# A change to a kernel

A Trainium2 kernel in raw Bass. Each change is traced through the code before it is run; then its result is given, and at the end why.

## The inputs

From the reference program:

~~~python
D_MODEL = 1024
BATCH = 1
SEQ = 512
DEPTH = 1
N_HEADS = 8
HEAD_DIM = 64
N_KV_GROUPS = 2
HEADS_PER_GROUP = N_HEADS // N_KV_GROUPS
ATTN_WIDTH = N_HEADS * HEAD_DIM
KV_WIDTH = N_KV_GROUPS * HEAD_DIM
CMP_BLOCK = 32
CMP_STRIDE = 16
CMP_HIDDEN = 128
SEL_BLOCK = 64
SEL_TOP = 16
WINDOW = 512
Q_CHUNK = 64
FORCE_BONUS = 1.0e4
NEG_INF = -1.0e30
CONV_CH = 512
CONV_WIDTH = 31
FFN_DIM = 2816
FFN_CONV_WIDTH = 3
NORM_EPS = 1e-6
IN_SIZES = (ATTN_WIDTH, KV_WIDTH, KV_WIDTH, KV_WIDTH, KV_WIDTH, KV_WIDTH, KV_WIDTH,
            3 * N_HEADS, 2 * CONV_CH, 2 * D_MODEL)
N_IN = sum(IN_SIZES)
MIX_WIDTH = D_MODEL
ATTN_HEAD_DIM = 64
ATTN_WIDTH_2 = MIX_WIDTH // 2
ATTN_HEADS = ATTN_WIDTH_2 // ATTN_HEAD_DIM
ATTN_KV_HEADS = ATTN_HEADS // 4
ATTN_KV_WIDTH = ATTN_KV_HEADS * ATTN_HEAD_DIM
WINDOW_2 = 128
ATTN_BLOCK = 128
HGRN_KEY_DIM = 128
HGRN_WIDTH = MIX_WIDTH - ATTN_WIDTH_2
HGRN_HEADS = HGRN_WIDTH // HGRN_KEY_DIM
HGRN_VAL_DIM = HGRN_WIDTH // HGRN_HEADS
N_MOD = 6
def setup_inputs(seed=0):
    out = dict(first_inputs(seed))
    for name, value in second_inputs(seed + 1).items():
        if name != "x":
            out[name + "_2"] = value
    return out
def setup_inputs(seed=0):
    import zlib
    import numpy as np
    out = dict(_drawn_inputs(seed))
    spreads = {}
    factors = {'cmp_pe_k': 8.0,
     'cmp_pe_v': 2.763,
     'conv_dw_b': 3.592,
     'conv_ln_g': 2.725,
     'conv_ln_b': 7.485,
     'ffn_dw_b': 3.975,
     'mix_norm_g_2': 4.079,
     'b_in_2': 3.925,
     'attn_sinks_2': 64.0,
     'attn_out_g_2': 23.265,
     'hgrn_lb_logits_2': 8.0,
     'hgrn_out_g_2': 7.863,
     'ffn_norm_g_2': 3.659,
     'conv_b_2': 26.377}
    for name, (base, spread) in spreads.items():
        noise = np.random.default_rng([zlib.crc32(name.encode()), seed]).standard_normal(out[name].shape)
        drawn = base * np.exp(spread * noise) if base else spread * noise
        out[name] = __import__('jax').numpy.asarray(drawn.astype(out[name].dtype))
    for name, factor in factors.items():
        out[name] = (out[name] * factor).astype(out[name].dtype)
    return out
~~~

## The kernel

This version passes the check below. Parts that the changes do not touch are left out, as marked.

~~~python
import numpy as np
import concourse.bass as bass
from concourse import mybir
from contextlib import ExitStack
F32 = mybir.dt.float32
F32R = mybir.dt.float32r
I32 = mybir.dt.int32
U8 = mybir.dt.uint8
ALU = mybir.AluOpType
ACT = mybir.ActivationFunctionType
AX = mybir.AxisListType
P = 128
D = 1024
T = 512
KD = D // P
QT = T // P
HEADS = 8
DH = 64
PAIRS = HEADS // 2
CMP_BLOCK, CMP_STRIDE = 32, 16
# ... lines 21 to 27 left out
MASKED = 1.0e30
EPS = 1e-6
SLOPES = [2.0 ** -(h + 1) for h in range(HEADS)]
SCALE = DH ** -0.5
HG = 4
NMOD = 6
LEVELS = [1, 2, 4, 8, 16, 32, 64]
S_CMP, S_Q, S_K, S_V, S_U, S_MERGE = 0, 2, 6, 8, 10, 18
S_ATTN, S_CONV, S_OUT, S_UP, S_DOWN = 34, 42, 50, 58, 102
S_FH, S_QH, S_IH, S_Q2, S_KV2, S_GH = 126, 130, 134, 138, 142, 144
# ... lines 38 to 40 left out
ALL = LEVELS + [128, 256]
GELU_C = 0.7978845608028654
# ... lines 43 to 48 stand in the diff
V_BANK = [2, 4, 2, 4, 5]
OFF_AT = {(0, 1): 0, (2, 3): 128, (0, 2): 256, (0, 3): 384, (1, 2): 512, (1, 3): 640}
EARLY_CHUNKS = S_GH - S_Q2
def chunk_at(j):
    return j + EARLY_CHUNKS if 0 <= j < len(CHUNKS) - EARLY_CHUNKS else None
def off_chunk_at(j):
    c = chunk_at(j)
    return c if c is not None and c >= N_SEL else None
def av_at(j):
    return (j - 20) // 3 if j >= 20 and (j - 20) % 3 == 0 and (j - 20) // 3 < HG else None
def gh_at(j):
    return (j - 19) // 3 if j >= 19 and (j - 19) % 3 == 0 and (j - 19) // 3 < HG else None
def small_rows():
# ... lines 62 to 67 left out
    at, where = 0, {}
# ... lines 69 to 72 left out
def evacuations():
    bank, freed = {}, {}
# ... lines 75 to 77 left out
        freed[s] = (who, count[who])
# ... lines 79 to 109 left out
def build(nc, a, out):
    where, n_small = small_rows()
    BANK, FREED = evacuations()
    NSM = (n_small + P - 1) // P
    ctx = ExitStack()
    with ctx:
        base = (nc.sbuf_base + 63) // 64 * 64
        end = nc.sbuf_usable_end
        offset = [base]
        def sb(name, shape, dtype=F32, at=None):
            size = int(np.prod(shape[1:])) * (1 if dtype == U8 else 4)
            if at is None:
                at = offset[0]
                offset[0] += (size + 31) // 32 * 32
            assert at + size <= end, (name, at, size, end)
            return nc.alloc_sbuf_tensor_at(name, list(shape), dtype, offset=at)
        def sem(name):
            return nc.alloc_semaphore(name)
# ... lines 128 to 135 left out
        ones = sb("ones", [P, P])
# ... lines 137 to 140 left out
        hn = sb("hn", [P, 2, T])
# ... lines 142 to 147 left out
        eps_t = sb("eps_t", [P, 1])
        scratch = sb("scratch", [P, 1])
# ... lines 150 to 194 left out
        ada = [sb(f"ada{n}", [P, KD, P], at=ada_at + 4096 * n) for n in range(2)]
        ada_sum = [sb(f"ada_sum{n}", [P, P], at=ada_at + 8192 + 512 * n) for n in range(2)]
        ua = sq
        uv = hn
# ... lines 199 to 203 left out
        hq = sb("hq", [P, HG, T])
        hk = sb("hk", [P, HG, T])
        f_at = offset[0]
        hf = sb("hf", [P, HG, T])
# ... lines 208 to 214 stand in the diff
        off = sb("off", [P, HG, 768])
        mask = sb("mask", [P, len(LEVELS), DH], U8)
        eye8 = sb("eye8", [P, P], U8)
# ... lines 218 to 224 stand in the diff
        ps = [nc.alloc_psum_tensor(f"ps{i}", [P, 512], F32) for i in range(8)]
        raw_in = [sem(f"raw_in{i}") for i in range(2)]
        hi_done, lo_done, tile_done = sem("hi_done"), sem("lo_done"), sem("tile_done")
        freed = {"act": sem("freed_by_act"), "dve": sem("freed_by_dve")}
# ... lines 229 to 231 left out
        consts = sem("consts")
# ... lines 233 to 236 left out
        n_lo = [sem("n_lo_even"), sem("n_lo_odd")]
# ... lines 238 to 260 left out
        f_ready, k_scaled, q_scaled, chunk_done, lvl_done, sel_done, off_copied, f_merged, g_merged = (
            sem("f_ready"), sem("k_scaled"), sem("q_scaled"), sem("chunk_done"), sem("lvl_done"),
            sem("sel_done"), sem("off_copied"), sem("f_merged"), sem("g_merged"))
        setup2 = sem("setup2")
# ... lines 265 to 271 left out
            sem("r_norm"), sem("r_hi"), sem("r_lo"), sem("gate2_silu"))
        y_ready, y_turned, stored = sem("y_ready"), sem("y_turned"), sem("stored")
# ... lines 274 to 280 stand in the diff
            at = where[name][0]
            return sm[:, at + i:at + i + n] if isinstance(i, int) else sm[:, bass.ds(i + at, n)]
# ... lines 283 to 286 left out
        def two_columns(w, cols, u, width=P):
            dst = raw[u % 2][:, :].rearrange("p (k n) -> p k n", k=KD)
            return [(dst[:, :, n * width:(n + 1) * width], k_tiles(w, 0, KD, c, width)) for n, c in enumerate(cols)]
        def paired_columns(w, c0, i, u):
            return two_columns(w, [c0 + g * 256 + (i + m) * DH for m in range(2) for g in range(2)], u, DH)
        def paired_rows(w, c0, u, nk_dst=PAIRS, more=None):
            dst = raw[u % 2][:, 0:nk_dst * 256].rearrange("p (k n) -> p k n", k=nk_dst)
            got = [(dst[g * DH:(g + 1) * DH, 0:PAIRS, :],
                    w[g * 256:(g + 1) * 256, c0:c0 + 256].rearrange("(i d) n -> d i n", d=DH)) for g in range(2)]
            if more is not None:
                got.append((dst[:, PAIRS:nk_dst, :], k_tiles(w, PAIRS * P, nk_dst - PAIRS, c0)))
# ... lines 298 to 353 left out
        def wait_bank(eng, s, shift=0):
            prev = max((t for t in range(s) if BANK[t] == BANK[s] and t in FREED), default=None)
            if prev is not None:
                who, n = FREED[prev]
                eng.wait_ge(freed[who], n + shift)
        def x_ready(eng, norm, k):
            if norm == 0:
                eng.wait_ge(x_copied, k + 1)
            else:
                s = {1: S_OUT + k, 4: S_OUT2 + k,
                     2: S_DOWN + k // 2 * 6 + 4 + k % 2, 5: S_DOWN2 + k // 2 * 6 + 4 + k % 2}[norm]
                eng.wait_ge(freed["dve"], FREED[s][1])
        SQ_BASE = {0: 0, 1: 8, 2: 16, 4: 24, 5: 32}
        HN_BASE = {0: 0, 1: 8, 3: 16, 4: 24}
        ROOT = {0: 1, 1: 2, 3: 3, 2: 4, 4: 5, 5: 6}
        def lo_ready(eng, norm, k):
            eng.wait_ge(n_lo[k % 2], (HN_BASE[norm] + k) // 2 + 1)
# ... lines 371 to 373 left out
        def small_dmas(eng, which):
            flat = rows[:, :, :]
            def put(name, rows_ap, c0=0, c1=P, n=None):
                at, n = where[name][0], n or where[name][1]
# ... lines 378 to 397 left out
            for g in range(2):
                put("bq", as_rows(b[:, g * 256:(g + 1) * 256], DH), g * DH, (g + 1) * DH)
                put("attn_out_g_2", as_rows(a["attn_out_g_2"][:, g * 256:(g + 1) * 256], DH), g * DH, (g + 1) * DH)
                put("pe_k", a["cmp_pe_k"][0], g * DH, (g + 1) * DH)
                put("pe_v", a["cmp_pe_v"][0], g * DH, (g + 1) * DH)
        small_total = [0, 0]
        def tables2(pool, link):
            pool.wait_ge(tile_done, S_FH)
            link(pool.memset(dist2[:, :], 0.0))
            link(pool.affine_select(out=dist2[:, :], in_=dist2[:, :], compare_op=ALU.is_ge, fill=MASKED,
                                    base=P, pattern=[[-1, 2 * P]], channel_multiplier=1))
            link(pool.affine_select(out=dist2[:, :], in_=dist2[:, :], compare_op=ALU.is_ge, fill=MASKED,
# ... lines 410 to 415 stand in the diff
                                    pattern=[[-1, P]], channel_multiplier=1))
            link(pool.tensor_copy(eye8[:, :], msk_f[:, :]))
            for n, b in enumerate(LEVELS):
                nb = P // (2 * b)
                v = msk_f[:, 0:DH].rearrange("p (m c) -> p m c", m=nb)
                link(pool.memset(msk_f[:, 0:DH], 1.0))
                link(pool.affine_select(out=v, in_=v, compare_op=ALU.is_ge, fill=0.0, base=0,
                                        pattern=[[-2 * b, nb], [0, b]], channel_multiplier=1))
                link(pool.affine_select(out=v, in_=v, compare_op=ALU.is_ge, fill=0.0, base=b - 1,
                                        pattern=[[2 * b, nb], [0, b]], channel_multiplier=-1))
                link(pool.tensor_copy(mask[:, n, :], msk_f[:, 0:DH]))
            pool.memset(msk_f[:, 0:1], 0.0).then_inc(setup2, 1)
        def pairs_of(x, b):
            return x[:, :, :].rearrange("p h t -> p (h t)").rearrange("p (m e c) -> p m e c", e=2, c=b)
        def hgrn_pool(pool, lo):
# ... lines 431 to 440 stand in the diff
                        pool.wait_ge(f_merged, n)
                    pool.tensor_tensor(g[:, :, 0, :], g[:, :, 0, :],
                                       f[:, :, 1, b - 1:b].to_broadcast([P, HG * T // (2 * b), b]),
# ... lines 444 to 451 left out
            for hd in range(HG):
                pool.wait_ge(av_copied, hd + 1)
                pool.tensor_tensor(hq[:, hd, :], hq[:, hd, :], kd[:, hd, :], ALU.mult).then_inc(r_scaled, 1)
            for hd in range(HG):
                pool.wait_ge(r_hi, hd + 1)
                pool.tensor_tensor(h_lo[:, PAIRS + hd, :], hq[:, hd, :], h_hi[:, PAIRS + hd, :].bitcast(F32),
# ... lines 458 to 462 left out
        def _(sp):
            for t in range(QT):
                sp.dma_start(x_in[:, t, :], a["x"][0, t * P:(t + 1) * P, :]).then_inc(x_loaded, 16)
            def unit(n):
                if n >= 2:
                    sp.wait_ge(lo_done, 2 * n - 2)
                for dst, src in LOADS[n]:
                    sp.dma_start(dst, src).then_inc(raw_in[n % 2], 16)
            unit(0)
            unit(1)
            def ada_load(n, c0=None, count=None):
                if n >= 2:
                    sp.wait_ge(ada_summed, n - 1 if count is None else count)
                sp.dma_start(ada[n % 2][:, :, :],
                             k_tiles(a["ada_w_2"][0], 0, KD, n * P if c0 is None else c0, P)).then_inc(ada_in[n % 2], 16)
            unit(2)
            for n, w in enumerate(("cmp_k_w1", "cmp_v_w1")):
                for g in range(2):
                    sp.dma_start(w1[n][g * DH:(g + 1) * DH, :, :],
                                 a[w][0].rearrange("(i d) n -> d i n", d=DH)).then_inc(w1_loaded, 16)
            for n in range(3, S_OUT // 2 + 1):
                unit(n)
            sp.wait_ge(tile_done, S_CONV)
# ... lines 486 to 530 left out
        def _(pool):
            chain = [0]
            def link(ins):
                chain[0] += 1
                ins.then_inc(pool_chain, 1)
                pool.wait_ge(pool_chain, chain[0])
            link(pool.memset(ident[:, :], 0.0))
            link(pool.affine_select(out=ident[:, :], in_=ident[:, :], compare_op=ALU.not_equal, fill=1.0,
                                    base=0, pattern=[[-1, P]], channel_multiplier=1))
            pool.memset(eps_t[:, :], EPS)
            pool.memset(ones[:, :], 1.0).then_inc(consts, 1)
# ... lines 542 to 545 left out
            link(pool.affine_select(out=dist[:, :], in_=dist[:, :], compare_op=ALU.is_ge, fill=MASKED,
                                    base=T - P, pattern=[[-1, T]], channel_multiplier=1))
# ... lines 548 to 550 left out
            link(pool.affine_select(out=cdist[:, :, :], in_=cdist[:, :, :], compare_op=ALU.is_ge, fill=MASKED,
                                    base=1 - CMP_BLOCK, pattern=cpat, channel_multiplier=1))
            link(pool.memset(cvalid[:, :, :], 1.0))
            pool.affine_select(out=cvalid[:, :, :], in_=cvalid[:, :, :], compare_op=ALU.is_ge, fill=0.0,
                               base=1 - CMP_BLOCK, pattern=cpat, channel_multiplier=1).then_inc(consts, 1)
            pool.memset(z[:, :, 0:PAD], 0.0).then_inc(consts, 1)
            def lo(s, slot=None, count=None):
                pool.wait_ge(hi_done, s + 1 if count is None else count)
# ... lines 559 to 563 left out
            def norm_lo(norm):
                for k in range(1, KD, 2):
                    pool.wait_ge(n_hi, HN_BASE[norm] + k + 1)
                    pool.tensor_tensor(h_lo[:, k, :], hn[:, 1, :], h_hi[:, k, :].bitcast(F32),
                                       ALU.subtract).then_inc(n_lo[1], 1)
# ... lines 569 to 575 left out
                    lo(None, S_UP + j, i * 4 + (S_UP + j + 5))
            for s in range(S_DOWN, S_Q2):
                lo(s)
                if s == S_FH + 3:
                    norm_lo(3)
                    tables2(pool, link)
            hgrn_pool(pool, lo)
            norm_lo(4)
            with pool.Fori(0, FT // 2 - 1) as i:
                for j in range(4):
                    lo(None, S_UP2 + j, i * 4 + (S_UP2 + j + 5))
# ... lines 587 to 589 left out
        def _(act):
            chain = [0]
            def link(ins):
                chain[0] += 1
                ins.then_inc(act_chain, 1)
                act.wait_ge(act_chain, chain[0])
            def hi(s):
# ... lines 597 to 600 left out
                if s >= 4:
                    act.wait_ge(tile_done, s - 3)
                nk = DEPTH_OF[s]
                part = raw[u % 2][:, 0:nk * 256].rearrange("p (k n) -> p k n", k=nk)
                act.activation(w_hi[s % 4][:, 0:nk, :], part[:, :, s % 2 * P:(s % 2 + 1) * P],
                               ACT.Copy).then_inc(hi_done, 1)
# ... lines 607 to 612 stand in the diff
                    act.wait_ge(summed, SQ_BASE[norm] + k - 1)
                act.activation(sq[:, k % 2, :], xT[:, k, :], ACT.Square).then_inc(squared, 1)
            def root(norm):
                act.wait_ge(summed, SQ_BASE[norm] + KD)
                act.activation(rstd[:, :], ps[7][:, :], ACT.Sqrt, scale=1.0 / D, bias=eps_t[:, 0:1]).then_inc(rooted, 1)
            def norm_hi(norm, shift=None):
                for k in range(KD):
                    act.wait_ge(normed, HN_BASE[norm] + k + 1)
                    t = hn[:, k % 2, :]
                    if shift is None:
# ... lines 623 to 625 left out
                    else:
                        act.activation(t, t, ACT.Identity, bias=shift(k)).then_inc(shifted, 1)
                        act.wait_ge(shifted, (HN_BASE[norm] - HN_BASE[3] + k) // 2 + 1)
                        act.activation(h_hi[:, k, :], t, ACT.Copy).then_inc(n_hi, 1)
            small_dmas(act, 0)
            act.dma_start(w2[:, 0, :], a["cmp_k_w2"][0]).then_inc(misc_loaded, 16)
# ... lines 632 to 637 stand in the diff
            for s in range(4):
                hi(s)
# ... lines 640 to 645 left out
            act.wait_ge(consts, 3)
            for h in range(HEADS):
                g, i = divmod(h, PAIRS)
                dst = cbias[:, g * 16:(g + 1) * 16, :].rearrange("p (t i) n -> p t i n", i=PAIRS)[:, :, i, :]
                act.activation(dst, cdist[:, :, :], ACT.Copy, scale=SLOPES[h]).then_inc(cbias_ready, 1)
# ... lines 651 to 663 left out
            act.activation(hn[0:24, 0, :], ps[2][0:24, :], ACT.Sigmoid).then_inc(gate_ready, 1)
# ... lines 665 to 667 left out
            for s in range(S_U, S_MERGE):
# ... lines 669 to 673 left out
                if n % 4 >= 2:
# ... lines 675 to 678 left out
                    if j >= 2:
                        act.wait_ge(freed["dve"], FREED[S_U + (n // 4 - 1) * 4 + n % 2][1])
                    act.wait_ge(tile_done, s + 1)
                    act.activation(sgt[j % 2], ps[BANK[s]][:, :], ACT.Sigmoid).then_inc(freed["act"], 1)
# ... lines 683 to 724 left out
                act.activation(att_hi[:, i, :], qT[:, i, :], ACT.Copy).then_inc(att_hi_done, 1)
            for c in range(2):
# ... lines 727 to 732 stand in the diff
                    act.wait_ge(ln_sqsum, c - 1)
                act.activation(sq[:, c % 2, :], acc[:, c, :], ACT.Square).then_inc(ln_sq, 1)
            hi(S_ATTN + 4)
            act.wait_ge(ln_sqsum, CC)
            act.activation(rstd[:, :], ps[5][:, :], ACT.Sqrt, scale=1.0 / CONV_CH, bias=eps_t[:, 0:1]).then_inc(ln_root, 1)
# ... lines 738 to 746 left out
            for c in range(2, 4):
                x = mg[:, c * 4:(c + 1) * 4, :]
                act.wait_ge(freed["act"], FREED[S_MERGE + 4 * c + 3][1])
                act.activation(x, x, ACT.Sigmoid).then_inc(gate_sig, 1)
            for s in range(S_CONV, S_OUT):
                hi(s + 4)
                m = s - S_CONV
# ... lines 754 to 759 stand in the diff
            norm_hi(1)
            def ffn_act(s0, second):
                wname, bname = ("conv_w_2", "conv_b_2") if second else ("ffn_dw_w", "ffn_dw_b")
                wide = FT if second else 2 * FT
                done0 = FREED[s0][1]
                with act.Fori(0, FT // 2) as i:
                    act.activation(scratch[:, :], eps_t[:, :], ACT.Silu)
                    for j in range(4):
# ... lines 768 to 771 left out
                        act.wait_ge(tile_done, i * 4 + (s - 3))
# ... lines 773 to 775 left out
                        if half == 0 or not second:
                            act.wait_ge(g_lo_done, i * 2 + (second * (FT + 2) + t + 1))
                            act.wait_ge(tile_done, i * 4 + (s0 + j + 1))
# ... lines 779 to 781 left out
                        if half == 1:
                            act.wait_ge(freed["dve"], i * 4 + (done0 + t))
# ... lines 784 to 788 left out
            def act_down(s0, norm):
                for n in range(25):
                    if n >= 5 and n % 6 in (5, 0):
                        k = (n - 5) // 6 * 2 + (n % 6 == 0)
                        square(norm, k)
                        if norm == 2:
                            act.wait_ge(g_lo_done, FT + 2)
                            if k >= 2:
# ... lines 797 to 802 stand in the diff
            act_down(S_DOWN, 2)
            act.wait_ge(mean_ready, 2)
            act.activation(rstd[:, :], rstd[:, :], ACT.Sqrt).then_inc(rooted, 1)
            act.activation(sq[:, 1, :], ps[7][:, :], ACT.Sqrt, scale=1.0 / D, bias=eps_t[:, 0:1]).then_inc(rooted, 1)
# ... lines 807 to 812 left out
            for s in range(S_FH, S_GH):
                hi(s + 4)
                if s < S_QH:
                    evac(s, hf[:, s - S_FH, :], ACT.Sigmoid, bias=col("bfh", s - S_FH))
                elif s < S_IH:
                    evac(s, hq[:, s - S_QH, :], ACT.Silu, bias=col("bqh", s - S_QH))
# ... lines 819 to 826 left out
            for j in range(NI + 2):
# ... lines 828 to 845 left out
                if c is not None:
                    heads, _ = CHUNKS[c][1:]
                    act.wait_ge(chunk_done, c + 1)
                    bank = ps[CHUNK_BANK[c % 2]]
                    if CHUNKS[c][0] == 128:
                        dst = off[:, heads[0]:heads[0] + 2, 0:256]
                        src = bank[:, :].rearrange("p (h n) -> p h n", h=2)
                    else:
                        dst, src = off[:, heads[0], 256:768], bank[:, :]
                    act.activation(dst, src, ACT.Copy).then_inc(off_copied, 1)
                hd = av_at(j - 1)
                if hd is not None:
                    act.wait_ge(av_done, hd + 1)
                    act.activation(hq[:, hd, :], ps[CHUNK_BANK[hd % 2]][:, :], ACT.Copy).then_inc(av_copied, 1)
                    act.wait_ge(av_copied, hd + 1)
                    act.wait_ge(values_turned, HG + 1)
                    if hd >= 2:
                        act.wait_ge(r_sum, hd - 1)
                    act.activation(sq[:, hd % 2, :], hq[:, hd, :], ACT.Square).then_inc(r_sq, 1)
                n = gh_at(j)
                if n is not None:
                    hi(S_GH + n + 4)
                n = gh_at(j - 1)
                if n is not None:
                    act.wait_ge(q_scaled, len(ALL))
                    evac(S_GH + n, hgo[:, n, :], ACT.Identity, bias=col("bgh", n))
                if j >= 2 and (j - 1) % (2 * QT) == 0:
                    i = (j - 1) // (2 * QT) - 1
# ... lines 874 to 879 stand in the diff
                    act.wait_ge(n2_sum, i - 1)
                act.activation(sq[:, i % 2, :], q2T[:, i, :], ACT.Square).then_inc(n2_sq, 1)
            act.wait_ge(n2_sum, PAIRS)
            act.activation(rstd[:, :], ps[7][:, :], ACT.Sqrt, scale=1.0 / CONV_CH, bias=eps_t[:, 0:1]).then_inc(n2_root, 1)
            act.wait_ge(r_inv, 2 * HG)
            act.activation(kd[:, :, :], kd[:, :, :], ACT.Sqrt).then_inc(r_root, 1)
            act.wait_ge(freed["act"], FREED[S_GH + 3][1])
# ... lines 887 to 889 left out
                act.activation(h_hi[:, i, :], q2T[:, i, :], ACT.Copy).then_inc(n2_hi, 1)
            for hd in range(HG):
# ... lines 892 to 897 stand in the diff
            norm_hi(4, lambda k: mod[:, 3 * KD + k:3 * KD + k + 1])
# ... lines 899 to 905 left out
        def _(dve):
            chain = [0]
            def link(ins):
                chain[0] += 1
                ins.then_inc(dve_chain, 1)
                dve.wait_ge(dve_chain, chain[0])
            def norm(n, gain, shift=None, first=None):
# ... lines 913 to 923 left out
                for k in range(KD + 1):
# ... lines 925 to 930 left out
                    if m >= 0 and m % 2 == 0:
# ... lines 932 to 939 left out
                        ins.then_inc(n_lo[0], 1)
# ... lines 941 to 963 left out
            for n in range(2):
                dve.wait_ge(tile_done, n + 1)
# ... lines 966 to 972 left out
                ins.then_inc(freed["dve"], 1)
            dve.wait_ge(hid_done, 1)
            H = lambda n: hc[:, n, :, :, 0:NCMP]
            for g in range(2):
                dve.tensor_copy(hn[0:NCMP, 1, g * 256:(g + 1) * 256], ps[3 + g][0:NCMP, 0:256]).then_inc(hid_rows, 1)
# ... lines 978 to 984 left out
            def glu(n):
                s = S_U + n // 2 * 4 + n % 2
                dve.wait_ge(freed["act"], FREED[s + 2][1])
                dve.tensor_tensor(z[:, n, PAD:PAD + T], ps[BANK[s]][:, :], sgt[n % 2], ALU.mult).then_inc(freed["dve"], 1)
# ... lines 989 to 1124 left out
            for k in range(KD):
                s = S_OUT + k
                dve.wait_ge(tile_done, s + 1)
                dve.tensor_tensor(xT[:, k, :], ps[BANK[s]][:, :], xT[:, k, :], ALU.add).then_inc(freed["dve"], 1)
# ... lines 1129 to 1131 left out
            def ffn_dve(s0, second):
# ... lines 1133 to 1136 left out
                with dve.Fori(0, FT // 2) as i:
                    for j in range(4):
                        half, t = j // 2, j % 2
                        src = ps[BANK[s0 + j]]
                        if half and second:
                            dve.wait_ge(silu_done, i * 2 + (FT + t + 1))
                            dve.wait_ge(tile_done, i * 4 + (s0 + j + 1))
                            dve.tensor_tensor(uv[:, t, :], src[:, :], ua[:, t, :], ALU.mult).then_inc(freed["dve"], 1)
# ... lines 1145 to 1152 left out
                        dve.scalar_tensor_tensor(out=u[:, t, 2:T], in0=src[:, 0:T - 2], scalar=col(wname, m),
                                                 in1=u[:, t, 2:T], op0=ALU.mult, op1=ALU.add).then_inc(freed["dve"], 1)
                        if j == 1 and not second:
                            ada_reduce(ADA_EARLY, i * 16 + 16 * (ADA_EARLY // 2 + 1), i)
                    for t in range(2):
                        if second:
                            dve.wait_ge(freed["dve"], i * 4 + (FREED[s0][1] + 2 + t))
                            dve.sem_inc(prod_done, 1)
                        else:
                            dve.wait_ge(silu_done, i * 2 + (t + 1))
                            dve.wait_ge(freed["dve"], i * 4 + (FREED[s0][1] + 2 + t))
# ... lines 1164 to 1173 left out
            for n in range(24):
                if n % 6 >= 4:
                    k = n // 6 * 2 + n % 2
                    dve.wait_ge(tile_done, S_DOWN + n + 1)
                    dve.tensor_tensor(xT[:, k, :], ps[BANK[S_DOWN + n]][:, :], xT[:, k, :],
                                      ALU.add).then_inc(freed["dve"], 1)
# ... lines 1180 to 1201 left out
            for h in range(HG):
                dve.wait_ge(freed["act"], FREED[S_FH + h][1])
                dve.tensor_scalar(hf[:, h, :], hf[:, h, :], lower[:, 3, h:h + 1], lower[:, 2, h:h + 1],
                                  ALU.mult, ALU.add).then_inc(f_ready, 1)
                dve.wait_ge(f_ready, 2 * h + 1)
                dve.tensor_scalar(hk[:, h, :], hf[:, h, :], -1.0, 1.0, ALU.mult, ALU.add).then_inc(f_ready, 1)
            def take_values(n, dst):
                dve.wait_ge(values_turned, n + 1)
                dve.tensor_copy(dst, ps[V_BANK[n]][:, :].rearrange("p (t n) -> p t n", t=QT)).then_inc(values_copied, 1)
            for h in range(HG - 1):
                take_values(h, iN[:, :, h * P:(h + 1) * P])
# ... lines 1213 to 1221 stand in the diff
                b = ALL[n]
                dve.wait_ge(g_merged, n + 1)
                f = pairs_of(hf, b)
                dve.tensor_tensor(f[:, :, 1, :], f[:, :, 1, :],
# ... lines 1226 to 1231 stand in the diff
                    return
                dve.wait_ge(chunk_done, c + 1)
                if n is None:
                    in_tiles = lambda x: x.rearrange("p (t n) -> p t n", t=QT)
                    dve.copy_predicated(in_tiles(hs[:, heads[0], :]), eye8[:, :].unsqueeze(1).to_broadcast([P, QT, P]),
                                        in_tiles(ps[CHUNK_BANK[c % 2]][:, :])).then_inc(sel_done, 1)
                else:
                    half = HG * T // (2 * kind) // 2
                    m0 = half * (heads[0] // 2)
                    by_tile = lambda x: x.rearrange("p (r m) c -> p r m c", m=DH // kind)
                    sel = mask[:, n, :].rearrange("p (m c) -> p m c", c=kind).unsqueeze(1)
                    dve.copy_predicated(by_tile(pairs_of(hs, kind)[:, m0:m0 + half, 1, :]),
                                        sel.to_broadcast([P, T // DH, DH // kind, kind]),
                                        by_tile(ps[CHUNK_BANK[c % 2]][:, :].rearrange("p (m c) -> p m c", c=kind)))\
# ... lines 1246 to 1256 stand in the diff
                    take_values(HG - 1, iN[:, :, (HG - 1) * P:HG * P])
                hgrn_step(s - S_Q2)
            take_values(HG, v2N[:, :, :])
            for j in range(NI + 2):
                if j < NI:
# ... lines 1262 to 1270 left out
                    link(dve.tensor_tensor_reduce(out=sc2[:, r, 0:L], in0=ps[4 + r][:, 0:L], in1=dist2[:, 2 * P - L:],
# ... lines 1272 to 1285 left out
                if hd is not None:
# ... lines 1287 to 1290 left out
                    dve.reciprocal(kd[:, hd, 0:256], kd[:, hd, 0:256]).then_inc(r_inv, 1)
                hd = av_at(j - 4)
                if hd is not None:
                    dve.reciprocal(kd[:, hd, 256:T], kd[:, hd, 256:T]).then_inc(r_inv, 1)
# ... lines 1295 to 1305 left out
            for hd in range(HG):
                dve.wait_ge(r_scaled, hd + 1)
                dve.scalar_tensor_tensor(out=hq[:, hd, :], in0=hq[:, hd, :], scalar=col("hgrn_out_g_2", hd),
                                         in1=hgo[:, hd, :], op0=ALU.mult, op1=ALU.mult).then_inc(r_norm, 1)
            def gated_residual(s, k, gate):
                dve.wait_ge(tile_done, s + 1)
                dve.scalar_tensor_tensor(out=xT[:, k, :], in0=ps[BANK[s]][:, :], scalar=mod[:, gate * KD + k:gate * KD + k + 1],
                                         in1=xT[:, k, :], op0=ALU.mult, op1=ALU.add).then_inc(freed["dve"], 1)
# ... lines 1314 to 1325 left out
        def _(pe):
# ... lines 1327 to 1330 left out
            def tile(s, x, xl, k0=0, first=True, last=True, part=(0, None), ready=None, signal=True):
# ... lines 1332 to 1342 left out
                if hi_k == nk and signal:
                    ins.then_inc(tile_done, 1)
            def norm_sum(n, k):
                pe.wait_ge(squared, SQ_BASE[n] + k + 1)
                pe.matmul(ps[7][:, :], ones[:, :], sq[:, k % 2, :], start=k == 0, stop=k == KD - 1).then_inc(summed, 1)
# ... lines 1348 to 1475 left out
            for c in range(CC):
                pe.wait_ge(ln_sq, c + 1)
                pe.matmul(ps[5][:, :], ones[:, :], sq[:, c % 2, :], start=c == 0, stop=c == CC - 1).then_inc(ln_sqsum, 1)
# ... lines 1479 to 1482 left out
            def ada_tile(n, buf, count):
                pe.wait_ge(ada_summed, count)
                pe.matmul(ps[6][:, bass.ds(n, 1)] if not isinstance(n, int) else ps[6][:, n:n + 1],
                          ada_sum[buf][:, :], ones[:, 0:1], start=True, stop=True).then_inc(ada_done, 1)
# ... lines 1487 to 1494 left out
            def ffn_pe(s0, norm):
                with pe.Fori(0, FT // 2) as i:
                    for j in range(4):
                        s = s0 + j
                        pe.wait_ge(lo_done, i * 4 + (s + 1))
                        pe.wait_ge(freed["dve"], i * 4 + (FREED[s][1] - 4))
# ... lines 1501 to 1505 left out
                        ins.then_inc(tile_done, 1)
# ... lines 1507 to 1527 left out
            def turn_values(n):
                pe.wait_ge(freed["act"], FREED[S_IH + n if n < HG else S_KV2 + 1][1])
# ... lines 1530 to 1534 left out
            for n in range(HG):
# ... lines 1536 to 1538 left out
            def chunk(c):
                kind, heads, n = CHUNKS[c]
                bank = ps[CHUNK_BANK[c % 2]]
                if c >= 2:
                    if c - 2 < N_SEL:
# ... lines 1544 to 1561 stand in the diff
                    elif kind == 128:
                        todo = [(hd % 2 * 256 + m * P, 2 * m, m * P, P) for m in range(2)]
# ... lines 1564 to 1573 stand in the diff
                tile(s, h_hi, h_lo)
                if s == S_Q2:
                    turn_values(HG - 1)
                chunk(s - S_Q2)
            turn_values(HG)
            pe.wait_ge(values_copied, HG + 1)
            def scores2(j):
                i, g, t = ITEMS[j]
                L = P if t == 0 else 2 * P
                grp = slice(g * DH, (g + 1) * DH)
# ... lines 1584 to 1588 left out
            for j in range(NI + 2):
# ... lines 1590 to 1595 left out
                if hd is not None:
                    pe.wait_ge(sel_done, N_SEL)
                    pe.wait_ge(off_copied, len(CHUNKS) - N_SEL)
# ... lines 1599 to 1634 left out
                if hd is not None:
# ... lines 1636 to 1638 left out
                    pe.matmul(ps[R_BANK][:, :], ones[:, :], sq[:, hd % 2, :], start=True, stop=True).then_inc(r_sum, 1)
            pe.wait_ge(av_copied, HG)
            for i in range(PAIRS):
                pe.wait_ge(n2_sq, i + 1)
                pe.matmul(ps[7][:, :], ones[:, :], sq[:, i % 2, :], start=i == 0, stop=i == PAIRS - 1).then_inc(n2_sum, 1)
# ... lines 1644 to 1677 left out
~~~

## The check

Each version is built for the chip and then run in the instruction-level simulator with its race detector on. The run must end, and the outputs must be finite and agree with the reference within bounds. A version can fail by a data race, a semaphore race, a deadlock, NaN or inf, wrong values, a read of memory that it has not written, or a refusal by the build. The simulator fills memory that was never written with NaN and refuses most reads of bytes that still belong to an earlier tile.

## Change 1, to the kernel above

~~~diff
--- before.py
+++ after.py
@@ -43,6 +43,7 @@
 CHUNKS = [(1, (h,), None) for h in range(HG)]
 CHUNKS += [(b, (2 * c, 2 * c + 1), n) for n, b in enumerate(ALL[:-1]) for c in range(2)]
 CHUNKS += [(256, (h,), len(ALL) - 1) for h in range(HG)]
+SUMMED_CHUNKS = HG + 2
 N_SEL = HG + 2 * len(LEVELS)
 CHUNK_BANK = [3, 7]
 R_BANK = 1
@@ -208,7 +209,7 @@
         hgo = sb("hgo", [P, HG, T], at=f_at)
         hg = sb("hg", [P, HG, T])
         iN = sb("iN", [P, QT, T])
-        qd = sb("qd", [P, HG, T // 2])
+        qd = [sb(f"qd{n}", [P, HG, T // 2]) for n in range(2)]
         kd = sb("kd", [P, HG, T])
         hs = sb("hs", [P, HG, T])
         off_at = offset[0]
@@ -218,7 +219,9 @@
         dist2 = sb("dist2", [P, 2 * P])
         sc2 = sb("sc2", [P, 2, 2 * P])
         pT2 = sb("pT2", [P, 2, 2 * P])
-        msk_f = sb("msk_f", [P, P], at=off_at)
+        msk_f = sb("msk_f", [P, P], at=off_at + 8192)
+        kd_odd = sb("kd_odd", [P, HG, T], at=off_at)
+        keys_at = [None if n == 0 else kd_odd if n in (1, 3, 5) else kd for n in range(len(ALL))]
         assert offset[0] <= end, (offset[0], end)
         offset[0] = G0
         y_out = sb("y_out", [P, QT, D])
@@ -274,7 +277,7 @@
         y_copied = [sem("y_copied_act"), sem("y_copied_dve")]
         v_turned, v_copied, hid_rows, hid_turned, sig_turned = (
             sem("v_turned"), sem("v_copied"), sem("hid_rows"), sem("hid_turned"), sem("sig_turned"))
-        r_scaled = sem("r_scaled")
+        r_scaled, multiplied = sem("r_scaled"), sem("multiplied")
         values_turned, values_copied = sem("values_turned"), sem("values_copied")
         act_chain, dve_chain, pool_chain = sem("act_chain"), sem("dve_chain"), sem("pool_chain")
         def col(name, i=0, n=1):
@@ -410,6 +413,7 @@
                                     base=-1, pattern=[[1, 2 * P]], channel_multiplier=-1))
             link(pool.memset(hg[:, :, :], 1.0))
             link(pool.memset(kd[:, :, :], 0.0))
+            link(pool.memset(kd_odd[:, :, :], 0.0))
             link(pool.memset(hs[:, :, :], 0.0))
             link(pool.memset(msk_f[:, :], 0.0))
             link(pool.affine_select(out=msk_f[:, :], in_=msk_f[:, :], compare_op=ALU.not_equal, fill=1.0, base=0,
@@ -431,10 +435,12 @@
             s = S_Q2
             pool.wait_ge(f_ready, 2 * HG)
             for n, b in enumerate(ALL):
-                g, f, k, kk = pairs_of(hg, b), pairs_of(hf, b), pairs_of(hk, b), pairs_of(kd, b)
+                g, f, k = pairs_of(hg, b), pairs_of(hf, b), pairs_of(hk, b)
                 if n:
-                    if n >= 2:
-                        pool.wait_ge(lvl_done, n)
+                    kk = pairs_of(keys_at[n], b)
+                    before = [m for m in range(1, n) if keys_at[m] is keys_at[n]]
+                    if before:
+                        pool.wait_ge(lvl_done, before[-1] + 1)
                     pool.tensor_tensor(kk[:, :, 0, :], k[:, :, 0, :], g[:, :, 0, :], ALU.mult).then_inc(k_scaled, 1)
                 if n < len(ALL) - 1:
                     if n:
@@ -607,6 +613,8 @@
             def evac(s, dst, func=ACT.Copy, src=None, **kw):
                 act.wait_ge(tile_done, s + 1)
                 act.activation(dst, ps[BANK[s]][:, :] if src is None else src, func, **kw).then_inc(freed["act"], 1)
+            def load_sqrt():
+                act.activation(scratch[:, :], eps_t[:, :], ACT.Sqrt)
             def square(norm, k):
                 x_ready(act, norm, k)
                 if k >= 2:
@@ -632,6 +640,7 @@
             act.dma_start(w2[:, 1, :], a["cmp_v_w2"][0]).then_inc(misc_loaded, 16)
             act.dma_start(sinks[:, 0, :], a["attn_sinks_2"].to_broadcast([P, HEADS])).then_inc(misc_loaded, 16)
             act.dma_start(wg[:, :, :], k_tiles(w_in, 0, KD, 1280, 24)).then_inc(wg_loaded, 16)
+            load_sqrt()
             for k in range(KD):
                 square(0, k)
             root(0)
@@ -727,6 +736,7 @@
                 x = mg[:, c * 4:(c + 1) * 4, :]
                 act.wait_ge(freed["act"], FREED[S_MERGE + 4 * c + 3][1])
                 act.activation(x, x, ACT.Sigmoid).then_inc(gate_sig, 1)
+            load_sqrt()
             for c in range(CC):
                 act.wait_ge(ln_centred, c + 1)
                 if c >= 2:
@@ -754,6 +764,8 @@
                 act.wait_ge(merged, m + 1)
                 act.activation(h_hi[:, m, :], mg[:, m, :], ACT.Copy).then_inc(m_hi, 1)
             for k in range(KD):
+                if k == KD - 1:
+                    load_sqrt()
                 hi(S_OUT + k + 4)
                 square(1, k)
             root(1)
@@ -797,6 +809,8 @@
                                 act.wait_ge(summed2, k - 1)
                             act.activation(hn[:, k % 2, :], xT[:, k, :], ACT.Square,
                                            scale=col("final_g", k)).then_inc(squared2, 1)
+                    if n == 23:
+                        load_sqrt()
                     if n < 24:
                         hi(s0 + n + 4)
             ffn_act(S_UP, 0)
@@ -874,6 +888,7 @@
                     act.wait_ge(pv2_done, 2 * QT * (i + 1))
                     act.activation(q2T[:, i, :], ps[2][:, :], ACT.Copy).then_inc(o2_copied, 1)
             act.wait_ge(r_sum, HG)
+            load_sqrt()
             for i in range(PAIRS):
                 act.wait_ge(o2_copied, i + 1)
                 if i >= 2:
@@ -892,6 +907,8 @@
                 act.wait_ge(r_norm, hd + 1)
                 act.activation(h_hi[:, PAIRS + hd, :], hq[:, hd, :], ACT.Copy).then_inc(r_hi, 1)
             for k in range(KD):
+                if k == KD - 1:
+                    load_sqrt()
                 hi(S_OUT2 + k + 4)
                 square(4, k)
             root(4)
@@ -1213,9 +1230,9 @@
             dve.wait_ge(freed["act"], FREED[S_QH + 3][1])
             def scale_queries(n):
                 b = ALL[n]
-                if n:
-                    dve.wait_ge(lvl_done, n)
-                dst = qd[:, :, :].rearrange("p h t -> p (h t)").rearrange("p (m c) -> p m c", c=b)
+                if n >= 2:
+                    dve.wait_ge(lvl_done, n - 1)
+                dst = qd[n % 2][:, :, :].rearrange("p h t -> p (h t)").rearrange("p (m c) -> p m c", c=b)
                 dve.tensor_tensor(dst, pairs_of(hq, b)[:, :, 1, :], pairs_of(hf, b)[:, :, 1, :],
                                   ALU.mult).then_inc(q_scaled, 1)
             def merge_decays(n):
@@ -1226,6 +1243,18 @@
                                   f[:, :, 0, b - 1:b].to_broadcast([P, HG * T // (2 * b), b]),
                                   ALU.mult).then_inc(f_merged, 1)
                 dve.wait_ge(f_merged, n + 1)
+            def multiply(c):
+                kind, heads, n = CHUNKS[c]
+                if c >= 2:
+                    dve.wait_ge(chunk_done, c - 1)
+                out = hn[:, c % 2, :]
+                if n is None:
+                    ins = dve.tensor_tensor(out, hq[:, heads[0], :], hk[:, heads[0], :], ALU.mult)
+                else:
+                    keys = hk[:, heads[0]:heads[0] + 2, :].rearrange("p h (m e) -> p h m e", e=2)[:, :, :, 0]
+                    ins = dve.tensor_tensor(out.rearrange("p (h m) -> p h m", h=2),
+                                            qd[0][:, heads[0]:heads[0] + 2, :], keys, ALU.mult)
+                ins.then_inc(multiplied, 1)
             def take_scores(c):
                 kind, heads, n = CHUNKS[c]
                 if n is not None and kind > 64:
@@ -1246,11 +1275,18 @@
                        .then_inc(sel_done, 1)
             def hgrn_step(c):
                 take_scores(c)
-                nxt = CHUNKS[c + 1][2] if c + 1 < len(CHUNKS) else None
-                if nxt is not None and nxt != CHUNKS[c][2]:
-                    if nxt:
-                        merge_decays(nxt - 1)
-                    scale_queries(nxt)
+                if c + 2 < SUMMED_CHUNKS:
+                    multiply(c + 2)
+                n = CHUNKS[c][2]
+                if n is not None and n != CHUNKS[c - 1][2] and n + 1 < len(ALL):
+                    merge_decays(n)
+                    scale_queries(n + 1)
+            dve.wait_ge(n_lo[0], (HN_BASE[3] + KD) // 2)
+            dve.wait_ge(n_lo[1], (HN_BASE[3] + KD) // 2)
+            multiply(0)
+            multiply(1)
+            scale_queries(0)
+            dve.wait_ge(q_scaled, 1)
             dve.wait_ge(setup2, 1)
             for s in range(S_Q2, S_GH):
                 if s == S_Q2:
@@ -1544,18 +1580,14 @@
                         pe.wait_ge(sel_done, c - 1)
                     else:
                         pe.wait_ge(off_copied, c - 1 - N_SEL)
-                if n is None:
-                    pe.wait_ge(f_ready, 2 * HG)
-                    pe.wait_ge(freed["act"], FREED[S_QH + 3][1])
-                    for t in range(QT):
-                        tk = slice(t * P, (t + 1) * P)
-                        ins = pe.matmul(bank[:, tk], hk[:, heads[0], tk], hq[:, heads[0], tk], start=True, stop=True)
-                    ins.then_inc(chunk_done, 1)
-                    return
-                pe.wait_ge(q_scaled, n + 1)
-                if n:
+                if c < SUMMED_CHUNKS:
+                    pe.wait_ge(multiplied, c + 1)
+                    ins = pe.matmul(bank[:, :], ones[:, :], hn[:, c % 2, :], start=True, stop=True)
+                    heads = ()
+                else:
+                    pe.wait_ge(q_scaled, n + 1)
                     pe.wait_ge(k_scaled, n)
-                keys = kd if n else hk
+                    keys = keys_at[n]
                 for hd in heads:
                     if kind == 256:
                         todo = [(m * 256, m, 0, 256) for m in range(2)]
@@ -1564,10 +1596,10 @@
                     else:
                         todo = [(hd % 2 * 256 + t * 64, t, t * 64, 64) for t in range(QT)]
                     for at, t, q0, nq in todo:
-                        ins = pe.matmul(bank[:, at:at + nq], keys[:, hd, t * P:(t + 1) * P], qd[:, hd, q0:q0 + nq],
+                        ins = pe.matmul(bank[:, at:at + nq], keys[:, hd, t * P:(t + 1) * P], qd[n % 2][:, hd, q0:q0 + nq],
                                         start=True, stop=True)
                 ins.then_inc(chunk_done, 1)
-                if c + 1 == len(CHUNKS) or CHUNKS[c + 1][2] != n:
+                if n is not None and (c + 1 == len(CHUNKS) or CHUNKS[c + 1][2] != n):
                     pe.wait_ge(chunk_done, c + 1)
                     pe.sem_inc(lvl_done, 1)
             for s in range(S_Q2, S_GH):
~~~

### Trace

1. The diff in order.
   - `SUMMED_CHUNKS = HG + 2` is 6.
   - `qd` becomes two [P, 4, 256] buffers, 4096 bytes per partition more.
   - `msk_f` moves to `off_at + 8192`; `kd_odd` (8192 bytes) sits at `off_at`; `keys_at` picks a key buffer per level.
   - New semaphore `multiplied`. Pool gains a memset of `kd_odd`, and `hgrn_pool` waits `lvl_done` only for the previous user of the same key buffer.
   - ACT gains `load_sqrt` (reads `eps_t`, writes `scratch`) at seven places.
   - DVE: `scale_queries` writes `qd[n % 2]`; `multiply(c)` writes `hn[:, c % 2, :]`; `hgrn_step` is reordered; four set-up calls and waits precede `setup2`.
   - PE: chunks 0 to 5 use `ones` with `hn`; later chunks use `keys_at[n]` and `qd[n % 2]`; the `lvl_done` condition changes.

2. Chunk numbers. `ALL` has 9 levels. Chunks 0-3 have n None, 4-5 n=0, 6-7 n=1, up to 18-19 n=7 and 20-23 n=8. `N_SEL` is 4+14=18, so the six summed chunks are exactly n None and n=0.

3. Are the values of the summed chunks the same? For n None the kept entries are `eye8`'s diagonal, whose value is sum over p of hq·hk at one t. `ones` as stationary puts that column sum on every row. For n=0, `out` is laid out h·256+m, and the old `at` was `hd % 2 * 256 + t * 64`, the same layout. Keys are hk at even positions and the queries are the odd ones. Shapes are [P, 2, 256] on both inputs, and the output is 512 fp32, one bank. The values agree.

4. Does `hn` hold live data at `multiply(0)`? The waits are `n_lo[0]` and `n_lo[1]` at (16+8)//2 = 12. Norm 3's last even and odd lo subtractions are the 12th on each semaphore, and each follows the ACT copy through `n_hi`. Reuse: `multiply(2)` waits `chunk_done` 1, `multiply(5)` waits 4, each the PE read of the same half. The old contents are finished with.

5. Inputs of `multiply`. `hq` is covered by the wait on `FREED[S_QH + 3]`. `hk` of heads 0 to 2 lies under the last wait, `f_ready` 7. Head 3 increments to 8 and is read first by `multiply(3)` in step 1, after `chunk_done` 2, which needs `multiplied` 2 from a later DVE instruction. The Trainium skill calls VectorE's queue strict FIFO, so those increments come behind head 3's write. `multiply(4)` in step 2 reads `qd[0]` after `dve.wait_ge(q_scaled, 1)`. Closed.

6. Double buffers of queries. `scale_queries(1)` writes the fresh `qd[1]`. n=2 waits `lvl_done` 1, after chunk 5, which implies both DVE reads of `qd[0]` in `multiply(4)` and `multiply(5)`. n=8 waits 7, level 6's last matmul. PE increments `lvl_done` after chunks 5, 7, ..., and `n is not None` keeps chunk 3 from incrementing. The counts hold.

7. n=1, 3, 5 use `kd_odd`, the rest above n=0 `kd`. Pool n=3 waits 2, n=4 waits 3, n=5 waits 4, n=6 waits 5, n=7 waits 7, n=8 waits 8: each is the previous user's level plus one. First writes at n=1 and n=2 follow linked memsets, so the halves no level writes are zeros. `msk_f` covers 8192 to 8704 and misses `kd_odd`. `off` is first copied for chunk 18, after `chunk_done` 19, past the last `kd_odd` read in chunk 15. What earlier phase owned the bytes at `off_at`, and the space total, are in left-out lines.

8. Can the reordered steps block? Step 4 does `merge_decays(0)`, needing `g_merged` 1, which has no level wait in front. Step 16 needs `g_merged` 7 and `lvl_done` 6; chunk 15 needs `sel_done` 14, `q_scaled` 6 and `k_scaled` 5. Step 18 skips the chunk wait and needs `g_merged` 8, from Pool n=7 after `lvl_done` 7. PE gives that after chunk 17, which needs `sel_done` 16. All are earlier than the waiting step, so no cycle shows.

9. Removed PE waits: `f_ready` 8 and `freed["act"]` for n None now come through `multiplied`; `q_scaled` for n=0 comes through DVE's own wait. PE's later waits on `q_scaled` and `k_scaled` remain for n of 1 and up.

10. `load_sqrt`: `act.activation(scratch[:, :], eps_t[:, :], ACT.Sqrt)`. Who writes `eps_t`, and what orders it? Pool does `pool.memset(eps_t[:, :], EPS)` after `ident`'s linked memset and select, and the following memset of `ones` increments `consts`. The first reader before the change was `root(0)`, behind `summed` 8, whose matmuls read `ones`. The FFN's Silu dummy and every other `load_sqrt` come after `act.wait_ge(consts, 3)`.

11. The first `load_sqrt()` stands after the `wg` DMA and before `square(0, 0)`. In front of it ACT prints only `small_dmas(act, 0)` and DMA issues to `w2`, `sinks` and `wg`. The first printed wait, `x_ready`, comes after it in `square`, and `consts` is waited only after the first four `hi` calls. Issuing a DMA orders nothing against Pool. The engines run separate streams joined only by semaphores, as the Trainium skill says in its big-picture page. Some of `small_dmas` is left out; what it prints is DMA placement, with no wait.

12. So Pool's write and ACT's read of the same `eps_t` bytes are unordered. If ACT arrives first it also reads unwritten bytes, though `scratch` feeds nothing printed. That depends on timing; the missing order does not.

13. Weighing: the chunk rework closes at every printed count, its riskiest access being `hn`, held by `n_lo` 12. The early `load_sqrt` has no ordering with the memset on the printed lines, on any schedule. The forecast is a data race on `eps_t`, with an unwritten read as the second form. A wait hidden in `small_dmas` is the main way this could pass.

Verdict before the run: it fails with a data race (chance of passing: 24 in 100).

### Result

The version failed with a data race.

~~~text
RaceCondition: Single-core race (core 0)
READ(eps_t_74) without proper synchronization with prior op WRITE(eps_t_74) which is Pool instruction #8, but this READ is only synchronized with Pool instructions through #4.
Prior Instruction I-465 :  PL Memset wait:S[pool_chain]>=2 out=[dt.float32@eps_t_74_set:[[1, 128], [1, 1]]] mode=Const constant=897988541 
Current Instruction I-1029 : ACT Activation out=[dt.float32@scratch_75_set:[[1, 128], [1, 1]]] in=[dt.float32@eps_t_74_set:[[1, 128], [1, 1]], 0, 1, 0] func=ActivationFunctionType.Sqrt 
~~~

## Trying a fix

Steps 10 to 12 found this fault. I-1029 is the first `load_sqrt()`. I-465 is the `eps_t` memset, Pool #8, behind `pool_chain` 2, while the read is synchronized only through #4. Waiting for `consts` 1, raised by the following `ones` memset, supplies the order and keeps the early call.

~~~diff
--- before.py
+++ after.py
@@ -641,4 +641,5 @@
             act.dma_start(sinks[:, 0, :], a["attn_sinks_2"].to_broadcast([P, HEADS])).then_inc(misc_loaded, 16)
             act.dma_start(wg[:, :, :], k_tiles(w_in, 0, KD, 1280, 24)).then_inc(wg_loaded, 16)
+            act.wait_ge(consts, 1)
             load_sqrt()
             for k in range(KD):
~~~

`consts` reaches 1 only after the `ones` memset, which follows the `eps_t` memset in Pool's stream, and nothing printed before it waits for ACT, so no cycle arises. The later increments of `consts` come from Pool after the counted one, so the wait should not race. Every later `load_sqrt` follows this wait. The remaining risk is a second fault in the chunk rework, likeliest in the earlier owners of the bytes under `kd_odd`. Chance of passing: 83 in 100.

The patched version passed the check.

The patched version passed the check, though it was not run on a chip. The patch cures the fault: the wait puts Pool's `eps_t` memset before the first `load_sqrt()`. It gives up only the freedom of that call, and of the ACT work behind it, to start before `consts` reaches 1. The risk that the forecast saw in the bytes under `kd_odd` did not show. No other printed place needs mending.

## Why change 1 failed

The deciding rule is that a read must be synchronized with the prior write, even when its result is discarded. Before the change `root(0)` had this order through `summed` 8, whose matmuls read `ones`, set after `eps_t`; the wait that orders those matmuls after the memset of `ones` is not among the printed lines. By the Trainium skill's GPSIMD page, an instruction completes when all eight cores are done, and each starts the next after its own share, so the completion of the `ones` memset also covers the `eps_t` memset.

On a chip the Sqrt could see stale bytes, but its result goes only to `scratch`, which no printed line reads. The value is discarded, so no harm to the outputs is shown by the code.

The trace in hindsight. The forecast was right. Steps 10 to 12 decided it, by naming the memset, the first later reader and the lack of any wait between.

False: step 1, "`load_sqrt` ... at seven places"; the diff adds six call sites, one of them inside `act_down`. Also step 1, "four set-up calls and waits precede `setup2`"; there are three calls and three waits.

Step 11 rested on the left-out part of `small_dmas` having no wait; the message settles only that no earlier ACT wait covered the `eps_t` memset. Step 7 left the earlier owner of `off_at` and the space total open; the build accepted the space, and the patched version, which keeps the chunk rework, ran without a second fault.

To carry over. When a dummy activation is added early to preload a table, check who writes its input operand and whether the read is already ordered after that write, by a direct wait or through a chain of waits over other engines, even if its result is discarded.
